# Rescheduling weight prefetch, query and score order, gate batches, gathers and tail gating in the fused FoX, stick-breaking and PEER block

A Trainium2 kernel in raw Bass, reviewed for correctness before it was run.

## The reference

~~~python
import math
import jax, jax.numpy as jnp
from jax import lax
import numpy as np
D_MODEL = 2048
BATCH = 1
SEQ = 512
DEPTH = 1
CHUNK = 64
Q_BLOCK = 128
HEAD_DIM = 128
N_FOX_HEADS = 8
N_SB_HEADS = 8
D_FOX = N_FOX_HEADS * HEAD_DIM
D_SB = N_SB_HEADS * HEAD_DIM
D_MIX = D_FOX + D_SB
D_IN = 4 * D_FOX + 3 * D_SB + N_FOX_HEADS
N_KEYS = 128
N_EXPERTS = N_KEYS * N_KEYS
PEER_HEADS = 8
PEER_TOPK = 16
PEER_DKEY = 256
PEER_HALF = PEER_DKEY // 2
PEER_TOK_BLOCK = 128
EPS = 1e-6
kernel_name = "fox_stickbreak_peer_hybrid_block"
def rmsnorm(x, g):
    xf = x.astype(jnp.float32)
    r = lax.rsqrt(jnp.mean(xf * xf, axis=-1, keepdims=True) + EPS)
    return (xf * r).astype(x.dtype) * g
def fox_block(q_blk, k_ctx, v_ctx, c_q, c_k, t0):
    logits = jnp.einsum('bhqd,bhkd->bhqk', q_blk, k_ctx,
                        preferred_element_type=jnp.float32) * (HEAD_DIM ** -0.5)
    logits = logits + c_q[..., :, None] - c_k[..., None, :]
    tq = t0 + jnp.arange(q_blk.shape[2])
    tk = jnp.arange(k_ctx.shape[2])
    mask = tk[None, :] <= tq[:, None]
    logits = jnp.where(mask, logits, -jnp.inf)
    p = jax.nn.softmax(logits, axis=-1)
    return jnp.einsum('bhqk,bhkd->bhqd', p.astype(v_ctx.dtype), v_ctx)
def stick_breaking_block(q_blk, k_ctx, v_ctx, t0):
    z = jnp.einsum('bhqd,bhkd->bhqk', q_blk, k_ctx,
                   preferred_element_type=jnp.float32) * (HEAD_DIM ** -0.5)
    tq = t0 + jnp.arange(q_blk.shape[2])
    tk = jnp.arange(k_ctx.shape[2])
    mask = tk[None, :] < tq[:, None]
    log_beta = jax.nn.log_sigmoid(z)
    log_1mb = jnp.where(mask, jax.nn.log_sigmoid(-z), 0.0)
    suffix = lax.cumsum(log_1mb, axis=3, reverse=True) - log_1mb
    a = jnp.where(mask, jnp.exp(log_beta + suffix), 0.0)
    return jnp.einsum('bhqk,bhkd->bhqd', a.astype(v_ctx.dtype), v_ctx)
def hybrid_mixer(xn, w_in, b_forget, q_norm_g, k_norm_g, w_out):
    B, S, _ = xn.shape
    proj = xn @ w_in
    def heads(t, n_heads):
        return t.reshape(B, S, n_heads, HEAD_DIM).transpose(0, 2, 1, 3)
    o = 0
    q_f = rmsnorm(heads(proj[..., o:o + D_FOX], N_FOX_HEADS), q_norm_g); o += D_FOX
    k_f = rmsnorm(heads(proj[..., o:o + D_FOX], N_FOX_HEADS), k_norm_g); o += D_FOX
    v_f = heads(proj[..., o:o + D_FOX], N_FOX_HEADS); o += D_FOX
    gate_f = jax.nn.sigmoid(proj[..., o:o + D_FOX]); o += D_FOX
    q_s = heads(proj[..., o:o + D_SB], N_SB_HEADS); o += D_SB
    k_s = heads(proj[..., o:o + D_SB], N_SB_HEADS); o += D_SB
    v_s = heads(proj[..., o:o + D_SB], N_SB_HEADS); o += D_SB
    f_logit = proj[..., o:o + N_FOX_HEADS].astype(jnp.float32) + b_forget
    log_f = jax.nn.log_sigmoid(f_logit)
    c = jnp.cumsum(log_f, axis=1).transpose(0, 2, 1)
    fox_out, sb_out = [], []
    for i in range(S // Q_BLOCK):
        t0 = i * Q_BLOCK
        end = t0 + Q_BLOCK
        fox_out.append(fox_block(q_f[:, :, t0:end], k_f[:, :, :end], v_f[:, :, :end],
                                 c[:, :, t0:end], c[:, :, :end], t0))
        sb_out.append(stick_breaking_block(q_s[:, :, t0:end], k_s[:, :, :end],
                                           v_s[:, :, :end], t0))
    fox = jnp.concatenate(fox_out, axis=2).transpose(0, 2, 1, 3).reshape(B, S, D_FOX)
    sb = jnp.concatenate(sb_out, axis=2).transpose(0, 2, 1, 3).reshape(B, S, D_SB)
    mixed = jnp.concatenate([fox * gate_f, sb], axis=-1)
    return mixed @ w_out
def peer_ffn(xn, w_pq, sub_keys, u, v):
    B, S, D = xn.shape
    T = B * S
    xt = xn.reshape(T, D)
    q = (xt @ w_pq).reshape(T, PEER_HEADS, 2, PEER_HALF)
    s = jnp.einsum('thcd,hcnd->thcn', q, sub_keys,
                   preferred_element_type=jnp.float32)
    s1, i1 = lax.top_k(s[:, :, 0], PEER_TOPK)
    s2, i2 = lax.top_k(s[:, :, 1], PEER_TOPK)
    cand = (s1[..., :, None] + s2[..., None, :]).reshape(T, PEER_HEADS, PEER_TOPK * PEER_TOPK)
    cidx = (i1[..., :, None] * N_KEYS + i2[..., None, :]).reshape(T, PEER_HEADS, PEER_TOPK * PEER_TOPK)
    top_s, pos = lax.top_k(cand, PEER_TOPK)
    idx = jnp.take_along_axis(cidx, pos, axis=-1)
    g = jax.nn.softmax(top_s, axis=-1).astype(xn.dtype)
    n_blk = T // PEER_TOK_BLOCK
    E = PEER_HEADS * PEER_TOPK
    def block(args):
        xb, ib, gb = args
        ub = u[ib]
        h = jax.nn.gelu(jnp.einsum('ted,td->te', ub, xb), approximate=False)
        vb = v[ib]
        return jnp.einsum('te,ted->td', gb * h, vb)
    out = lax.map(block, (xt.reshape(n_blk, PEER_TOK_BLOCK, D),
                          idx.reshape(n_blk, PEER_TOK_BLOCK, E),
                          g.reshape(n_blk, PEER_TOK_BLOCK, E)))
    return out.reshape(B, S, D)
def setup_inputs(seed: int = 0) -> dict:
    key = jax.random.key(seed)
    ks = jax.random.split(key, 14)
    f32 = jnp.float32
    nrm = lambda k, shape, scale: jax.random.normal(k, shape, f32) * scale
    return {
        "x": jax.random.normal(ks[0], (BATCH, SEQ, D_MODEL), f32),
        "attn_norm_g": 1.0 + nrm(ks[1], (DEPTH, D_MODEL), 0.02),
        "w_in": nrm(ks[2], (DEPTH, D_MODEL, D_IN), D_MODEL ** -0.5),
        "b_forget": 3.0 + nrm(ks[3], (DEPTH, N_FOX_HEADS), 0.5),
        "q_norm_g": 1.0 + nrm(ks[4], (DEPTH, HEAD_DIM), 0.02),
        "k_norm_g": 1.0 + nrm(ks[5], (DEPTH, HEAD_DIM), 0.02),
        "w_out": nrm(ks[6], (DEPTH, D_MIX, D_MODEL), D_MIX ** -0.5),
        "ffn_norm_g": 1.0 + nrm(ks[7], (DEPTH, D_MODEL), 0.02),
        "w_peer_q": nrm(ks[8], (DEPTH, D_MODEL, PEER_HEADS * PEER_DKEY), D_MODEL ** -0.5),
        "peer_sub_keys": nrm(ks[9], (DEPTH, PEER_HEADS, 2, N_KEYS, PEER_HALF), PEER_HALF ** -0.5),
        "peer_u": nrm(ks[10], (DEPTH, N_EXPERTS, D_MODEL), D_MODEL ** -0.5),
        "peer_v": nrm(ks[11], (DEPTH, N_EXPERTS, D_MODEL), PEER_HEADS ** -0.5),
    }
def reference(x, attn_norm_g, w_in, b_forget, q_norm_g, k_norm_g, w_out,
              ffn_norm_g, w_peer_q, peer_sub_keys, peer_u, peer_v):
    h = x
    for l in range(DEPTH):
        xn = rmsnorm(h, attn_norm_g[l])
        h = h + hybrid_mixer(xn, w_in[l], b_forget[l], q_norm_g[l], k_norm_g[l], w_out[l])
        hn = rmsnorm(h, ffn_norm_g[l])
        h = h + peer_ffn(hn, w_peer_q[l], peer_sub_keys[l], peer_u[l], peer_v[l])
    return h
_drawn_inputs = setup_inputs
def setup_inputs(seed=0):
    import zlib
    import numpy as np
    out = dict(_drawn_inputs(seed))
    spreads = {}
    factors = {'q_norm_g': 7.606, 'k_norm_g': 6.608}
    for name, (base, spread) in spreads.items():
        noise = np.random.default_rng([zlib.crc32(name.encode()), seed]).standard_normal(out[name].shape)
        drawn = base * np.exp(spread * noise) if base else spread * noise
        out[name] = __import__('jax').numpy.asarray(drawn.astype(out[name].dtype))
    for name, factor in factors.items():
        out[name] = (out[name] * factor).astype(out[name].dtype)
    return out
~~~

## The kernel before

This version passed the check below.

Parts that the change does not touch are left out, as marked.

~~~python
from contextlib import ExitStack
import concourse.bass as bass
from concourse import mybir
F32 = mybir.dt.float32
F32R = mybir.dt.float32r
BF16 = mybir.dt.bfloat16
U32 = mybir.dt.uint32
ALU = mybir.AluOpType
ACT = mybir.ActivationFunctionType
AX = mybir.AxisListType
P = 128
T = 512
D = 2048
TB = T // P
KC = D // P
HD = 128
NFOX = 8
NSB = 8
HEADS = NFOX + NSB
PH = 8
TOPK = 16
NKEYS = 128
GRP = 4
NGRP = NKEYS // GRP
CH = D // 512
LAG = 9
DB = TB - 1
TD = DB * P
NMAIN = NGRP - LAG
GT = 32
NGC = TD // GT
SLOTS = PH * TOPK
TILES0, TILES = 6, 10
GM = 5
GTAIL = (2, 1)
G_TAIL0 = GM * NMAIN
EPS = 1e-6
SCALE = float(HD) ** -0.5
LOWEST = -3.0e38
MASKED = -1.0e30
N_FOX = 1
N_SB = N_FOX + 4 * NFOX
N_OUT = N_SB + 3 * NSB
N_PQ = N_OUT + CH * (HEADS // 4)
N_PRO = N_PQ + 2 * PH
N_MAIN = N_PRO + GRP * LAG
N_TAIL = N_MAIN + 2 * GRP * NMAIN
N_END = N_TAIL + GRP * LAG
assert TILES0 + DB * TILES == GRP * LAG
assert G_TAIL0 + (LAG // 2) * sum(GTAIL) + 1 == SLOTS
M_PQ = N_OUT
M_PRO = M_PQ + 2 * PH
M_MAIN = M_PRO + GRP * LAG
TOPK_STEPS = 21
FOX_OFF = [P * i * (i + 1) // 2 for i in range(TB + 1)]
COL_OFF = [0]
for _j in range(TB):
    COL_OFF.append(COL_OFF[-1] + P * (TB - _j))
TRI = FOX_OFF[TB]
def build(nc, x, attn_g, w_in, b_forget, q_g, k_g, w_out, ffn_g, ffn_row, w_pq, sub_keys, u, v, u_rows,
          v_rows, out):
    ctx = ExitStack()
    with ctx:
        def sb(name, shape, dt=F32):
            return ctx.enter_context(nc.sbuf_tensor(name, shape, dt))
        def sem(name):
            return ctx.enter_context(nc.semaphore(name))
        score_dram = nc.dram_tensor("score_scratch", [TB, P, 2 * PH * NKEYS], F32, kind="Internal").ap()
        gate_dram = nc.dram_tensor("gate_scratch", [NGC, P, NKEYS * GT], F32, kind="Internal").ap()
        act_dram = nc.dram_tensor("act_scratch", [NKEYS, P, TD], F32, kind="Internal").ap()
# ... lines 71 to 125 left out
        gate_piece = at(0, NKEYS * GT)
        s_cur = at(4096, 2048)
        o_ = 6144
        top_v = at(o_, 256).rearrange("p (h c k) -> p h c k", h=PH, c=2)
# ... lines 130 to 144 left out
        banks = [ctx.enter_context(nc.psum_tensor(f"bank{b}", [P, 512], F32)) for b in range(8)]
        gemm_bank = [banks[4], banks[5]]
        CHUNK_BANKS = [[banks[6], banks[7], banks[4], banks[5]], banks[0:4]]
        DENSE_BANKS = [[banks[6], banks[7], banks[3]], banks[0:3]]
        score_dram_j = score_dram.rearrange("b p (j n) -> j p b n", n=NKEYS)
        gate_groups = gate_dram.rearrange("c p (g n) -> g p c n", n=GRP * GT)
        act_groups = act_dram.rearrange("(g e) p t -> g p e t", e=GRP)
# ... lines 152 to 198 left out
        score_done = sem("score_done")
        score_out = sem("score_out")
        score_stored = [sem(f"score_stored{s}") for s in range(2)]
        cur_loaded = sem("cur_loaded")
        topk_step = sem("topk_step")
        diff_done = sem("diff_done")
        gexp_done = sem("gexp_done")
# ... lines 206 to 230 left out
        block = ctx.enter_context(nc.Block())
        def load(sp, k, src, i=0, stride=0):
            s = k % 2
            if isinstance(i, int) and k + stride * i < 2:
                pass
            else:
                sp.wait_ge(lo_done, k - 1 + stride * i)
            sp.dma_start(raw[s][:], src).then_inc(raw_loaded[s], 16)
        def split_hi(act, k, i=0, stride=0):
            s = k % 2
            act.wait_ge(raw_loaded[s], 16 * (k // 2 + 1) + 8 * stride * i)
            if not (isinstance(i, int) and k + stride * i < 2):
                act.wait_ge(unit_done, k - 1 + stride * i)
            nc.scalar.activation(wh[s][:], raw[s][:], ACT.Copy).then_inc(hi_done, 1)
        def split_lo(pool, k, i=0, stride=0):
            s = k % 2
            pool.wait_ge(hi_done, k + 1 + stride * i)
            nc.gpsimd.tensor_tensor(wl[s][:], raw[s][:], wh[s][:].bitcast(F32),
                                    ALU.subtract).then_inc(lo_done, 1)
        def gemm(pe, k, m, i=0, stride=0, mstride=0, width=T, between=None):
            s, b = k % 2, m % 2
            w_h = wh[s][:].rearrange("p (c e) -> p c e", e=P)
            w_l = wl[s][:].rearrange("p (c e) -> p c e", e=P)
            pe.wait_ge(lo_done, k + 1 + stride * i)
            if not (isinstance(i, int) and m + mstride * i < 2):
                pe.wait_ge(freed[b], m // 2 + (mstride // 2) * i)
            dst = gemm_bank[b][:, 0:width]
            for c in range(KC):
                nc.tensor.matmul(dst, w_h[:, c], xh[:, c, 0:width], start=(c == 0), stop=False)
                nc.tensor.matmul(dst, w_h[:, c], xl[:, c, 0:width], start=False, stop=False)
                last = nc.tensor.matmul(dst, w_l[:, c], xh[:, c, 0:width], start=False,
                                        stop=(c == KC - 1))
                if c == KC - 1:
                    last.then_inc(unit_done, 1)
                if between is not None and c % 4 == 3:
                    between(c // 4)
        def chunk_unit(pe, k, set_, first, final, a_hi, a_lo, prev, i=0, stride=0):
            s = k % 2
            w_h = wh[s][:].rearrange("p (e n) -> p e n", e=GRP)
            w_l = wl[s][:].rearrange("p (e n) -> p e n", e=GRP)
            pe.wait_ge(lo_done, k + 1 + stride * i)
            for e in range(GRP):
                for tb, bank in enumerate(set_):
                    rows_ = slice(tb * P, tb * P + P)
                    begin = first and e == 0
                    end = final and e == GRP - 1
                    if begin:
                        prev(tb)
                    nc.tensor.matmul(bank[:], a_hi(e)[:, rows_], w_h[:, e], start=begin, stop=False)
                    nc.tensor.matmul(bank[:], a_hi(e)[:, rows_], w_l[:, e], start=False, stop=False)
                    mm = nc.tensor.matmul(bank[:], a_lo(e)[:, rows_], w_h[:, e], start=False, stop=end)
                    if end and tb < len(set_) - 1:
                        mm.then_inc(chunk_done, 1)
            mm.then_inc(unit_done, 1)
        def add_chunk(dve, k, done, c, set_, i=0, stride=0, dstride=0):
            for tb, bank in enumerate(set_):
                if tb < len(set_) - 1:
                    dve.wait_ge(chunk_done, done + tb + 1 + dstride * i)
                else:
                    dve.wait_ge(unit_done, k + 1 + stride * i)
                dst = acc[:, tb, c * 512:(c + 1) * 512] if isinstance(c, int) else \
                    acc[:, tb, bass.ds(c * 512, 512)]
                nc.vector.tensor_tensor(dst, bank[:], dst, ALU.add).then_inc(chunk_out, 1)
# ... lines 294 to 318 left out
        def norm_dve(dve, z):
            def scale_rows(tb):
# ... lines 321 to 324 left out
                if tb >= 2:
                    dve.wait_ge(turned, 16 * z + 4 * (tb - 1))
                nc.vector.tensor_scalar(rows[tb % 2], acc[:, tb, :], stat[:, 8 + tb:9 + tb], None,
                                        ALU.mult).then_inc(row_scaled, 1)
            def gain(n):
# ... lines 330 to 349 left out
            for n in range(16):
                if n < 15:
                    gain(n + 1)
                rest(n)
                if n % 4 == 3 and n // 4 + 2 < TB:
                    scale_rows(n // 4 + 2)
        def norm_pe(pe, z):
# ... lines 357 to 368 left out
        def zero(n):
            return isinstance(n, int) and n <= 0
        def wait_from(eng, s, n):
            if not zero(n):
                eng.wait_ge(s, n)
        def wait_apart(eng, s, n):
            if isinstance(n, int):
                wait_from(eng, s, n)
                return
# ... lines 378 to 390 left out
        def mixed_at(h):
            if isinstance(h, int):
                return mixed[:, h * T:(h + 1) * T]
            return mixed[:, bass.ds(h * T, T)]
        @block.sync
        def _(sp):
            for tb in range(TB):
                sp.dma_start(acc[:, tb, :], x[tb * P:(tb + 1) * P, :]).then_inc(x_loaded, 16)
            sp.dma_start(gains[:, 0, :], attn_g).then_inc(const_loaded, 16)
            sp.dma_start(gains[:, 1, :], ffn_g).then_inc(const_loaded, 16)
            sp.dma_start(qk_gain[:, 0:1], q_g).then_inc(const_loaded, 16)
            sp.dma_start(qk_gain[:, 1:2], k_g).then_inc(const_loaded, 16)
            sp.dma_start(bf[:], b_forget).then_inc(const_loaded, 16)
            for n in range(3):
                load(sp, n, w_in[n])
            with sp.Fori(0, (N_OUT - 3) // 2) as i:
                for k in (3, 4):
                    load(sp, k, w_in[i * 2 + k], i, 2)
            load(sp, N_OUT, w_out[0])
            load(sp, N_OUT + 1, w_out[1])
            for tb in range(TB):
                sp.wait_ge(mix_lo, tb + 1)
                sp.dma_start(acc[:, tb, :], x[tb * P:(tb + 1) * P, :]).then_inc(x_loaded, 16)
            sp.dma_start(gain_row, ffn_row.partition_broadcast(P)).then_inc(const_loaded, 16)
            with sp.Fori(0, 7) as i:
                for k in (2, 3):
                    load(sp, N_OUT + k, w_out[i * 2 + k], i, 2)
            load(sp, N_PQ, w_pq[0])
            load(sp, N_PQ + 1, w_pq[1])
            sp.wait_ge(xl_done, 32)
            sp.dma_start(keysT, sub_keys).then_inc(keys_loaded, 16)
            def store_scores(j0, i=0):
                j = j0 + 2 * i
                sp.wait_ge(score_out, j + 1)
                sp.dma_start(score_dram_j[j], s_out[j0 % 2].rearrange("p (b n) -> p b n", b=TB)
                             ).then_inc(score_stored[j0 % 2], 16)
            with sp.Fori(0, 7) as i:
                for k in (2, 3):
                    load(sp, N_PQ + k, w_pq[i * 2 + k], i, 2)
                    store_scores(k - 2, i)
            load(sp, N_PRO, u[0])
            store_scores(14)
            load(sp, N_PRO + 1, u[1])
            store_scores(15)
            def store_h(et, m, slot, i=0, ms=0):
                evacuated(sp, m, i, ms)
                sp.dma_start(act_dram[et], h_out[slot]).then_inc(h_stored[slot], 16)
            for s in range(2):
                sp.wait_ge(score_stored[s], 16 * PH)
            sp.sem_inc(gate_stored, 16)
            for s in range(2):
                sp.sem_inc(h_stored[s], 16)
            sp.sem_inc(gather_used, 2)
            sp.wait_ge(xtok_done, 1)
            sp.dma_start(s_cur, score_dram[TB - 1]).then_inc(cur_loaded, 16)
            for k in range(TILES0):
                load(sp, N_PRO + k + 2, u[k + 2])
                store_h(k, M_PRO + k, k % 2)
            sp.wait_ge(topk_step, TOPK_STEPS)
            sp.dma_start(s_cur, score_dram[0]).then_inc(cur_loaded, 16)
            with sp.Fori(0, DB) as t:
                for j in range(TILES):
                    k = TILES0 + j
                    if j >= TILES - 3:
                        q = j - (TILES - 3)
                        sp.wait_ge(gate_out, t * 32 + 8 * q + 10)
                        sp.dma_start(gate_dram[t * 4 + q], gate_piece).then_inc(gate_stored, 16)
                    load(sp, N_PRO + k + 2, u[t * TILES + (k + 2)], t, TILES)
                    store_h(t * TILES + k, M_PRO + k, k % 2, t, TILES)
                sp.wait_ge(topk_step, t * TOPK_STEPS + 2 * TOPK_STEPS)
                sp.dma_start(s_cur, score_dram[t + 1]).then_inc(cur_loaded, 16)
                sp.wait_ge(gate_out, t * 32 + 34)
                sp.dma_start(gate_dram[t * 4 + 3], gate_piece).then_inc(gate_stored, 16)
            def load_group(g):
                for s in range(2):
                    sp.wait_ge(h_stored[s], g * 32 + 48)
                sp.dma_start(h_grp.rearrange("p (e t) -> p e t", e=GRP), act_groups[g]).then_inc(grp_loaded, 16)
                sp.dma_start(g_grp.rearrange("p (c n) -> p c n", c=NGC), gate_groups[g]).then_inc(grp_loaded, 16)
            sp.wait_ge(gate_stored, 16 * NGC + 16)
            sp.wait_ge(chosen_done, 1 + DB)
            sp.wait_ge(cur_loaded, 16 * (2 + DB))
            load_group(0)
            def main_sp(g, last):
                for k in range(8):
                    kk = k + 2
                    if kk < 4:
                        src = u[g * 4 + (GRP * LAG + kk)]
                    elif kk < 8:
                        src = v[g * 4 + (kk - 4)]
                    elif not last:
                        src = u[g * 4 + (GRP * (LAG + 1) + kk - 8)]
                    else:
                        src = v[g * 4 + 4 + (kk - 8)]
                    load(sp, N_MAIN + kk, src, g, 8)
                    if k < 4:
                        store_h(g * 4 + (GRP * LAG + k), M_MAIN + k, k % 2, g, 4)
# ... lines 487 to 492 left out
            def tail_sp(i, r):
                sp.wait_ge(w_lo, i * 8 + 4 * (NMAIN + r + 1))
                load_group(i * 2 + (NMAIN + 1 + r))
                for c in range(CH):
                    load(sp, N_TAIL + 4 * r + c + 2, v[i * 8 + (4 * NMAIN + 4 * r + c + 2)], i, 8)
            with sp.Fori(0, LAG // 2) as i:
                tail_sp(i, 0)
                tail_sp(i, 1)
            for n in range(2, CH):
                load(sp, N_END - CH + n, v[CH * NGRP - CH + n])
            out_t = out.rearrange("(b p) d -> p b d", p=P)
            for c in range(CH):
# ... lines 505 to 511 left out
        def _(pool):
# ... lines 513 to 538 left out
            nc.gpsimd.tensor_copy(ident_b, ident[:]).then_inc(const_ready, 1)
            with pool.Fori(0, N_PRO // 2) as i:
                split_lo(pool, 0, i, 2)
                split_lo(pool, 1, i, 2)
            split_lo(pool, N_PRO - 1)
            split_lo(pool, N_PRO)
            with pool.Fori(0, (N_MAIN - N_PRO) // 2) as i:
                split_lo(pool, N_PRO + 1, i, 2)
                split_lo(pool, N_PRO + 2, i, 2)
            def gather(table, idx, j, q, i=0, qs=0):
                wait_apart(pool, gather_used, q + 1 + qs * i)
                nc.gpsimd.indirect_dma_start(
                    out=rows_g[q % 2], out_offset=None, in_=table,
                    in_offset=bass.IndirectOffsetOnAxis(ap=idx[:, j:j + 1], axis=0)
                ).then_inc(gathered[q % 2], 16)
            def group_gathers(ns, q0, grp, i=0, qs=0, gs=0):
                def issue(j):
                    if j == 0:
                        wait_apart(pool, idx_u_ready, grp + 1 + gs * i)
                    if j == ns:
                        wait_apart(pool, idx_v_ready, grp + 1 + gs * i)
                    gather(u_rows if j < ns else v_rows, idx_u if j < ns else idx_v, j % ns, q0 + j, i, qs)
                return issue
            pool.wait_ge(gate_stored, 16 * NGC + 16)
            first = group_gathers(GM, 0, 0)
            first(0)
            def main_pool(g, nxt):
                mine = group_gathers(GM, 0, 0, g, 2 * GM, 1)
                for k in range(8):
                    split_lo(pool, N_MAIN + k + 1, g, 8)
                    for j in [(1, 2), (3,), (4,), (5,), (6,), (7,), (8,), (9,)][k]:
                        mine(j)
                nxt(0)
            with pool.Fori(0, NMAIN - 1) as g:
                main_pool(g, group_gathers(GM, 2 * GM, 1, g, 2 * GM, 1))
            main_pool(NMAIN - 1, group_gathers(GTAIL[0], 2 * G_TAIL0, NMAIN))
            def tail_pool(i, nxt):
                q0 = 2 * G_TAIL0
                even = group_gathers(GTAIL[0], q0, NMAIN, i, 6, 2)
                odd = group_gathers(GTAIL[1], q0 + 4, NMAIN + 1, i, 6, 2)
                for c in range(CH):
                    split_lo(pool, N_TAIL + c + 1, i, 8)
                    if c < CH - 1:
                        even(c + 1)
                odd(0)
                split_lo(pool, N_TAIL + CH + 1, i, 8)
                odd(1)
                for c in range(1, CH):
                    split_lo(pool, N_TAIL + CH + c + 1, i, 8)
# ... lines 588 to 599 left out
        def _(act):
# ... lines 601 to 635 left out
            def fox_act(h, p):
                if p is not None:
                    gate_act(p)
                split_hi(act, 2, h, 4)
                if p is not None:
                    exp_act(p)
                else:
# ... lines 643 to 649 left out
                rms_act(h)
            fox_act(0, None)
            fox_act(1, 0)
            with act.Fori(2, NFOX) as h:
# ... lines 654 to 671 left out
            def stick_pair_act(i, peeled):
                for r in range(2):
                    k = N_SB + 3 * r
                    s = i * 2 + r
                    if peeled and r == 0:
                        gate_act(NFOX - 1)
                        split_hi(act, k + 1)
# ... lines 679 to 691 left out
            with act.Fori(1, NSB // 2) as i:
                stick_pair_act(i, False)
            value_act(N_OUT - 1)
            softplus_act(NSB - 1)
            act.wait_ge(unit_done, N_OUT)
            def mix_split(k):
                act.wait_ge(mixed_done, 4 * k + 4)
# ... lines 699 to 702 left out
            for k in (1, 2, 3):
                mix_split(k)
            with act.Fori(0, N_PQ - N_OUT >> 1) as i:
                split_hi(act, N_OUT + 1, i, 2)
                split_hi(act, N_OUT + 2, i, 2)
            act.wait_ge(chunk_out, 8 + 16)
            norm_act(act, 1)
            def query_out(k, m, i=0):
                act.wait_ge(unit_done, k + 1 + 2 * i)
                nc.scalar.activation(qp[(m - M_PQ) % 2], gemm_bank[m % 2][:],
                                     ACT.Copy).then_inc(freed[m % 2], 1)
            def query_slot(j, i, first):
                if not first:
                    act.wait_ge(score_done, 2 * i + j - 1)
                query_out(N_PQ + j, M_PQ + j, i)
            split_hi(act, N_PQ + 1)
            act.wait_ge(xtok_done, 1)
            query_slot(0, 0, True)
            split_hi(act, N_PQ + 2)
            query_slot(1, 0, True)
            with act.Fori(1, PH) as i:
                for j in (0, 1):
                    split_hi(act, N_PQ + j + 1, i, 2)
                    query_slot(j, i, False)
            def gelu_act(k, m, slot, et, i=0, ks=0, ets=0):
# ... lines 728 to 733 left out
            for k in range(TILES0):
                if k:
                    gelu_act(N_PRO + k - 1, M_PRO + k - 1, (k - 1) % 2, k - 1)
                split_hi(act, N_PRO + k + 1)
            weight_exp(1)
            with act.Fori(0, DB) as t:
                for j in range(TILES):
                    k = TILES0 + j
                    gelu_act(N_PRO + k - 1, M_PRO + k - 1, (k - 1) % 2, k - 1, t, TILES, TILES)
# ... lines 743 to 797 left out
        def _(dve):
# ... lines 799 to 811 left out
            def prob_dve(p):
# ... lines 813 to 816 left out
                for i in range(TB):
                    dve.wait_ge(rsum_inv, p * 4 + i + 1)
                    nc.vector.tensor_scalar(fox_at(prob, i), fox_at(prob, i), fox_stat[:, 8 + i:9 + i],
                                            None, ALU.mult).then_inc(prob_done, 1)
            def vtok_dve(a):
                dve.wait_ge(vt_done, a + 1)
# ... lines 823 to 827 left out
            def gate_dve(p):
                dve.wait_ge(freed[0], p * 2 + 3)
                nc.vector.tensor_scalar(gT, gT, 1.0, None, ALU.add).then_inc(gate_step, 1)
                dve.wait_ge(gate_step, p * 2 + 1)
                nc.vector.reciprocal(gT, gT).then_inc(gate_step, 1)
# ... lines 833 to 835 left out
            def decay_dve(h):
                wait_from(dve, logits_done, h * 4)
                pick = sel[:, h:h + 1] if isinstance(h, int) else sel[:, bass.ds(h, 1)]
                nc.vector.tensor_scalar(cl[0:PH], csum, pick, None, ALU.mult)
                nc.vector.tensor_scalar(cr[32:32 + PH], csum, pick, None, ALU.mult).then_inc(c_ready, 1)
            def rms_dve(h):
                for c, buf in enumerate((q_sq, k_sq)):
# ... lines 843 to 933 left out
            def score_out_dve(j, i=0):
                dve.wait_ge(score_done, i * 2 + j + 1)
                if not isinstance(i, int):
                    dve.wait_ge(score_stored[j], i * 16)
                nc.vector.tensor_copy(s_out[j], banks[j][:]).then_inc(score_out, 1)
            score_out_dve(0)
            score_out_dve(1)
            with dve.Fori(1, PH) as i:
                score_out_dve(0, i)
                score_out_dve(1, i)
            def choice_dve(nth, t=None):
                count = [0]
                def step(ins):
                    count[0] += 1
                    ins.then_inc(topk_step, 1)
                    wait_apart(dve, topk_step, nth * TOPK_STEPS + count[0])
                halves = [(h, c) for h in range(PH) for c in range(2)]
                def s_of(h, c):
                    return s_cur[:, (2 * h + c) * NKEYS:(2 * h + c + 1) * NKEYS]
                wait_apart(dve, cur_loaded, nth * 16 + 16)
                for r in range(2):
                    e = slice(8 * r, 8 * r + 8)
# ... lines 956 to 961 left out
                    if r == 0:
                        for h, c in halves:
                            last = nc.vector.match_replace(s_of(h, c), top_v[:, h, c, e], s_of(h, c), LOWEST)
                        step(last)
                cand = s_cur.rearrange("p (h a b) -> p h a b", h=PH, a=TOPK)
                cand_of = [s_cur[:, 256 * h:256 * h + 256] for h in range(PH)]
                best_h = best.rearrange("p (h k) -> p h k", h=PH)
                weight_h = weight.rearrange("p (h k) -> p h k", h=PH)
# ... lines 970 to 985 left out
                nc.vector.tensor_tensor(weight_h, best_h, best_h[:, :, 0:1].broadcast_to([P, PH, TOPK]),
                                        ALU.subtract).then_inc(diff_done, 1)
                nc.vector.tensor_scalar(pos2[:, 0:128], pos, 4, None, ALU.logical_shift_right)
                nc.vector.tensor_scalar(pos2[:, 128:256], pos, 15, None, ALU.bitwise_and)
                step(nc.vector.tensor_copy(top_if, top_i.rearrange("p h c k -> p (h c k)")))
                step(nc.vector.tensor_copy(pos2f, pos2))
                look = s_cur.rearrange("p (h k j) -> p h k j", h=PH, k=TOPK)
                look_s = s_cur.rearrange("p (s j) -> p s j", j=TOPK)
                idx_f = top_if.rearrange("p (h c k) -> p h c k", h=PH, c=2)
                for c in range(2):
# ... lines 996 to 1003 left out
                step(nc.vector.reciprocal(gsum[:, PH:2 * PH], gsum[:, 0:PH]))
                assert count[0] == TOPK_STEPS, count[0]
                gate_of = g_wt[:] if t is None else slots[:, 2, :]
                gate_ins = nc.vector.tensor_tensor(gate_of.rearrange("p (h k) -> p h k", h=PH), weight_h,
                                                   gsum[:, PH:2 * PH].unsqueeze(2).broadcast_to([P, PH, TOPK]),
                                                   ALU.mult)
                if t is None:
                    gate_ins.then_inc(gwt_done, 1)
                    nc.vector.scalar_tensor_tensor(out=g_idx[:], in0=slots[:, 0, :], scalar=float(NKEYS),
# ... lines 1013 to 1048 left out
            def slots_of(buf, s0, ns, i, ss):
                s = i * ss + s0
                return buf[:, s:s + ns] if isinstance(s, int) else buf[:, bass.ds(s, ns)]
            def set_idx(idx, ready, s0, ns, i=0, ss=0):
                nc.vector.tensor_copy(idx[:, 0:ns], slots_of(g_idx, s0, ns, i, ss)).then_inc(ready, 1)
# ... lines 1054 to 1071 left out
            set_idx(idx_u, idx_u_ready, 0, GM)
            def tail_mult(i, r):
                gate_mult(i * 2 + (NMAIN + r))
            def tail_rest(i, r):
                b = 4 * (r % 2)
                gate_rest(i * 2 + (NMAIN + r), lambda j: xh[:, b + j, 0:TD], lambda j: xl[:, b + j, 0:TD])
            def main_dve(g, last):
# ... lines 1079 to 1092 left out
                else:
                    set_idx(idx_u, idx_u_ready, GM, GM, g, GM)
                coefs(0, GM, 0, g, GM, 1)
                r(0)
                for c in range(CH):
                    if last and c == 2:
                        tail_mult(0, 0)
                    chunk(c)
                    if last and c == 2:
                        tail_rest(0, 0)
                    r(c + 1)
            with dve.Fori(0, NMAIN - 1) as g:
                main_dve(g, False)
            main_dve(NMAIN - 1, True)
            def tail_dve(i, r, next_ns):
                ns, s0 = GTAIL[r], G_TAIL0 + r * GTAIL[0]
                q0 = 2 * s0
                set_idx(idx_v, idx_v_ready, s0, ns, i, 3)
                dot(0, q0, i, 6)
                tail_mult(i, r + 1)
                tail_rest(i, r + 1)
                if ns > 1:
                    dot(1, q0 + 1, i, 6)
                set_idx(idx_u, idx_u_ready, s0 + ns, next_ns, i, 3)
                for c in range(CH):
                    if c == 2:
                        coefs(s0, ns, NMAIN + r, i, 3, 2)
                    if 2 <= c < ns + 2:
                        add_row(c - 2, q0 + ns + c - 2, i, 6)
                    add_chunk(dve, N_TAIL + 4 * r + c, 12 + 8 * (NMAIN + r) + 2 * c, c, DENSE_BANKS[c % 2], i,
                              8, 16)
            with dve.Fori(0, LAG // 2 - 1) as i:
                tail_dve(i, 0, GTAIL[1])
                tail_dve(i, 1, GTAIL[0])
            tail_dve(LAG // 2 - 1, 0, GTAIL[1])
            tail_dve(LAG // 2 - 1, 1, 1)
            s0, q0 = SLOTS - 1, 2 * SLOTS - 2
            set_idx(idx_v, idx_v_ready, s0, 1)
# ... lines 1131 to 1137 left out
        def _(pe):
            pe.wait_ge(const_ready, 1)
            norm_pe(pe, 0)
            pe.wait_ge(xl_done, 16)
            gemm(pe, 0, 0)
            def sumsq_pe(h):
                for c, buf in enumerate((q_sq, k_sq)):
# ... lines 1145 to 1180 left out
            def fox_pe(h, p):
                if p is not None:
                    logits_pe(p)
                gemm(pe, 1, 1, h, 4, 4)
                if p is not None:
                    vturn_pe(p, 3, p, 4)
                gemm(pe, 2, 2, h, 4, 4)
                if p is not None:
                    pturn_pe(p)
                gemm(pe, 3, 3, h, 4, 4)
                if p is not None:
                    out_pe(p, pt_out, p * 4 + 4)
                sumsq_pe(h)
                gemm(pe, 4, 4, h, 4, 4)
            fox_pe(0, None)
            fox_pe(1, 0)
            with pe.Fori(2, NFOX) as h:
                fox_pe(h, h - 1)
            def z_pe(s, k, i=0):
                evacuated(pe, k, i, 6)
                evacuated(pe, k + 1, i, 6)
                if isinstance(s, int) and s == 0:
                    pe.wait_ge(pt_out, 4 * NFOX)
                else:
# ... lines 1205 to 1218 left out
            def stick_pair_pe(i, peeled):
                for r in range(2):
                    k = N_SB + 3 * r
                    s = i * 2 + r
                    if peeled and r == 0:
                        logits_pe(NFOX - 1)
                        gemm(pe, k, k)
                        vturn_pe(NFOX - 1, 3, NFOX - 1, 4)
                        pturn_pe(NFOX - 1)
                        gemm(pe, k + 1, k + 1)
                        out_pe(NFOX - 1, pt_out, 4 * NFOX)
                        gemm(pe, k + 2, k + 2)
                    else:
                        z_pe(s - 1, k - 3, i)
                        gemm(pe, k, k, i, 6, 6)
                        vturn_pe(s + (NFOX - 1), k - 1, i, 6)
                        tri_pe(s - 1)
                        gemm(pe, k + 1, k + 1, i, 6, 6)
                        out_pe(s + (NFOX - 1), at_done, s * 4)
                        gemm(pe, k + 2, k + 2, i, 6, 6)
            stick_pair_pe(0, True)
            with pe.Fori(1, NSB // 2) as i:
                stick_pair_pe(i, False)
            z_pe(NSB - 1, N_OUT - 3)
            vturn_pe(HEADS - 1, N_OUT - 1)
            tri_pe(NSB - 1)
            out_pe(HEADS - 1, at_done, 4 * NSB)
            with pe.Fori(0, 2) as w:
                for r in range(2):
                    for q in range(4):
                        pe.wait_ge(mix_lo, q + 1)
                        chunk_unit(pe, N_OUT + 4 * r + q, CHUNK_BANKS[r], q == 0, q == 3,
                                   lambda e: xh[:, 4 * q + e, :], lambda e: xl[:, 4 * q + e, :],
                                   lambda tb: pe.wait_ge(chunk_out, w * 8 + 4 * r + tb + 1), w, 8)
            norm_pe(pe, 1)
            pe.wait_ge(xl_done, 32)
            def score_pe(j, i=0):
                evacuated(pe, M_PQ + j, i, 2)
                if not isinstance(i, int):
                    pe.wait_ge(score_out, i * 2 + (j - 1))
                b = j % 2
                for tb in range(TB):
                    n = i * 2 + j
                    mm = nc.tensor.matmul(banks[b][:, tb * P:(tb + 1) * P], qp[b][:, tb * P:(tb + 1) * P],
                                          keysT[:, n, :], start=True, stop=True)
                mm.then_inc(score_done, 1)
            gemm(pe, N_PQ, M_PQ)
            pe.wait_ge(keys_loaded, 16)
            score_pe(0)
            gemm(pe, N_PQ + 1, M_PQ + 1)
            score_pe(1)
            with pe.Fori(1, PH) as i:
                for j in range(2):
                    gemm(pe, N_PQ + j, M_PQ + j, i, 2, 2)
                    score_pe(j, i)
            for k in range(TILES0):
                gemm(pe, N_PRO + k, M_PRO + k, width=TD)
            def gate_batch(t, b):
                pe.wait_ge(hot_done, t * 32 + b + 1)
                pe.wait_ge(gate_out, t * 32 + b + 1)
                for n in range(4):
                    mm = nc.tensor.matmul(banks[6 + b % 2][:, n * P:(n + 1) * P],
                                          gh[:, (b % 2) * 512 + n * P:(b % 2) * 512 + (n + 1) * P].bitcast(F32),
                                          hot_gate[b % 2][:, n * P:(n + 1) * P], start=True, stop=True)
                mm.then_inc(gate_done, 1)
            with pe.Fori(0, DB) as t:
                for j in range(TILES):
                    q = j - (TILES - 4)
                    if q == 0:
                        pe.wait_ge(slots_done, t + 1)
                        for a in range(3):
                            mm = nc.tensor.transpose(banks[0][:, a * P:(a + 1) * P], slots[:, a, :], ident[:])
                        mm.then_inc(slots_turned, 1)
                    def between(part):
                        for b in ((), (0, 1), (2, 3, 4), (5, 6, 7))[part]:
                            gate_batch(t, 8 * q + b)
                    gemm(pe, N_PRO + TILES0 + j, M_PRO + TILES0 + j, t, TILES, TILES, TD,
                         between if q >= 0 else None)
            pe.wait_ge(gate_out, DB * 32 + 2)
            def v_chunk(k, d, c, a_hi, a_lo, i, stride, dstride):
                chunk_unit(pe, k, DENSE_BANKS[c % 2], True, True, a_hi, a_lo,
                           lambda tb: pe.wait_ge(chunk_out, 19 + 3 * d + tb + 3 * dstride * i), i, stride)
            with pe.Fori(0, NMAIN) as g:
                for k in range(GRP):
                    gemm(pe, N_MAIN + k, M_MAIN + k, g, 8, 4, TD)
                pe.wait_ge(w_lo, g * 4 + 4)
                for c in range(CH):
                    v_chunk(N_MAIN + GRP + c, c, c, lambda e: gh[:, e * TD:(e + 1) * TD],
                            lambda e: gl[:, e * TD:(e + 1) * TD], g, 8, 4)
            def tail_pe(i, r):
                pe.wait_ge(w_lo, i * 8 + 4 * (NMAIN + r + 1))
                w = 4 * (r % 2)
                for c in range(CH):
# ... lines 1312 to 1317 left out
_INS = ["x", "attn_g", "w_in", "b_forget", "q_g", "k_g", "w_out", "ffn_g", "ffn_row", "w_pq",
        "sub_keys", "u", "v", "u_rows", "v_rows"]
def kernel(x, attn_norm_g, w_in, b_forget, q_norm_g, k_norm_g, w_out, ffn_norm_g, w_peer_q,
# ... lines 1321 to 1335 left out
    data = {
# ... lines 1337 to 1341 left out
        "k_g": arr(k_norm_g)[0].reshape(P, 1),
        "w_out": np.ascontiguousarray(arr(w_out)[0].reshape(4, 4, P, CH, 512).transpose(3, 0, 2, 1, 4)
                                      ).reshape(-1, P, D),
        "ffn_g": np.ascontiguousarray(arr(ffn_norm_g)[0].reshape(KC, P).T),
        "ffn_row": arr(ffn_norm_g)[0],
        "w_pq": units(arr(w_peer_q)[0]),
        "sub_keys": np.ascontiguousarray(arr(peer_sub_keys)[0].reshape(2 * PH, NKEYS, P).transpose(2, 0, 1)),
        "u": np.ascontiguousarray(arr(peer_u)[0].reshape(NKEYS, P, KC, P).transpose(0, 3, 2, 1)
# ... lines 1350 to 1357 left out
    for name in _INS:
        a = np.ascontiguousarray(data[name])
        arrays[f"in_{name}"] = a
        args.append(nc.dram_tensor(f"in_{name}", a.shape, mybir.dt.from_np(a.dtype), kind="ExternalInput").ap())
    args.append(nc.dram_tensor("out_y", (T, D), F32, kind="ExternalOutput").ap())
# ... lines 1363 to 1367 left out
~~~

## The change

The change keeps the arithmetic and moves work so that engines wait less on each other. The sync queue fetches weight units earlier in the output projection and query phases, and it reloads `s_cur` as soon as the top-k steps release it. The tensor engine runs one query gemm ahead of the score matmuls and spreads the gate batches more finely through a gemm. Pool gathers are redistributed among the low-part splits, and the tail starts the next group's gate product before its first dot.

~~~diff
--- before.py
+++ after.py
@@ -261,10 +261,10 @@
                 last = nc.tensor.matmul(dst, w_l[:, c], xh[:, c, 0:width], start=False,
                                         stop=(c == KC - 1))
                 if c == KC - 1:
                     last.then_inc(unit_done, 1)
-                if between is not None and c % 4 == 3:
-                    between(c // 4)
+                if between is not None and c % 2 == 1:
+                    between(c // 2)
         def chunk_unit(pe, k, set_, first, final, a_hi, a_lo, prev, i=0, stride=0):
             s = k % 2
             w_h = wh[s][:].rearrange("p (e n) -> p e n", e=GRP)
             w_l = wl[s][:].rearrange("p (e n) -> p e n", e=GRP)
@@ -407,14 +407,16 @@
                 for k in (3, 4):
                     load(sp, k, w_in[i * 2 + k], i, 2)
             load(sp, N_OUT, w_out[0])
             load(sp, N_OUT + 1, w_out[1])
+            load(sp, N_OUT + 2, w_out[2])
+            load(sp, N_OUT + 3, w_out[3])
             for tb in range(TB):
                 sp.wait_ge(mix_lo, tb + 1)
                 sp.dma_start(acc[:, tb, :], x[tb * P:(tb + 1) * P, :]).then_inc(x_loaded, 16)
             sp.dma_start(gain_row, ffn_row.partition_broadcast(P)).then_inc(const_loaded, 16)
-            with sp.Fori(0, 7) as i:
-                for k in (2, 3):
+            with sp.Fori(0, 6) as i:
+                for k in (4, 5):
                     load(sp, N_OUT + k, w_out[i * 2 + k], i, 2)
             load(sp, N_PQ, w_pq[0])
             load(sp, N_PQ + 1, w_pq[1])
             sp.wait_ge(xl_done, 32)
@@ -423,15 +425,19 @@
                 j = j0 + 2 * i
                 sp.wait_ge(score_out, j + 1)
                 sp.dma_start(score_dram_j[j], s_out[j0 % 2].rearrange("p (b n) -> p b n", b=TB)
                              ).then_inc(score_stored[j0 % 2], 16)
-            with sp.Fori(0, 7) as i:
-                for k in (2, 3):
+            load(sp, N_PQ + 2, w_pq[2])
+            with sp.Fori(0, 6) as i:
+                for k in (3, 4):
                     load(sp, N_PQ + k, w_pq[i * 2 + k], i, 2)
-                    store_scores(k - 2, i)
+                    store_scores(k - 3, i)
+            load(sp, N_PQ + 15, w_pq[15])
+            store_scores(12)
             load(sp, N_PRO, u[0])
+            store_scores(13)
+            load(sp, N_PRO + 1, u[1])
             store_scores(14)
-            load(sp, N_PRO + 1, u[1])
             store_scores(15)
             def store_h(et, m, slot, i=0, ms=0):
                 evacuated(sp, m, i, ms)
                 sp.dma_start(act_dram[et], h_out[slot]).then_inc(h_stored[slot], 16)
@@ -455,11 +461,12 @@
                         q = j - (TILES - 3)
                         sp.wait_ge(gate_out, t * 32 + 8 * q + 10)
                         sp.dma_start(gate_dram[t * 4 + q], gate_piece).then_inc(gate_stored, 16)
                     load(sp, N_PRO + k + 2, u[t * TILES + (k + 2)], t, TILES)
+                    if j == TILES - 4:
+                        sp.wait_ge(topk_step, t * TOPK_STEPS + 2 * TOPK_STEPS)
+                        sp.dma_start(s_cur, score_dram[t + 1]).then_inc(cur_loaded, 16)
                     store_h(t * TILES + k, M_PRO + k, k % 2, t, TILES)
-                sp.wait_ge(topk_step, t * TOPK_STEPS + 2 * TOPK_STEPS)
-                sp.dma_start(s_cur, score_dram[t + 1]).then_inc(cur_loaded, 16)
                 sp.wait_ge(gate_out, t * 32 + 34)
                 sp.dma_start(gate_dram[t * 4 + 3], gate_piece).then_inc(gate_stored, 16)
             def load_group(g):
                 for s in range(2):
@@ -565,9 +572,9 @@
             def main_pool(g, nxt):
                 mine = group_gathers(GM, 0, 0, g, 2 * GM, 1)
                 for k in range(8):
                     split_lo(pool, N_MAIN + k + 1, g, 8)
-                    for j in [(1, 2), (3,), (4,), (5,), (6,), (7,), (8,), (9,)][k]:
+                    for j in ((1,), (2,), (3, 4), (5,), (6,), (7, 8), (9,), ())[k]:
                         mine(j)
                 nxt(0)
             with pool.Fori(0, NMAIN - 1) as g:
                 main_pool(g, group_gathers(GM, 2 * GM, 1, g, 2 * GM, 1))
@@ -1107,10 +1114,10 @@
             def tail_dve(i, r, next_ns):
                 ns, s0 = GTAIL[r], G_TAIL0 + r * GTAIL[0]
                 q0 = 2 * s0
                 set_idx(idx_v, idx_v_ready, s0, ns, i, 3)
+                tail_mult(i, r + 1)
                 dot(0, q0, i, 6)
-                tail_mult(i, r + 1)
                 tail_rest(i, r + 1)
                 if ns > 1:
                     dot(1, q0 + 1, i, 6)
                 set_idx(idx_u, idx_u_ready, s0 + ns, next_ns, i, 3)
@@ -1253,25 +1260,27 @@
             norm_pe(pe, 1)
             pe.wait_ge(xl_done, 32)
             def score_pe(j, i=0):
                 evacuated(pe, M_PQ + j, i, 2)
-                if not isinstance(i, int):
-                    pe.wait_ge(score_out, i * 2 + (j - 1))
+                wait_from(pe, score_out, i * 2 + (j - 1))
                 b = j % 2
                 for tb in range(TB):
                     n = i * 2 + j
                     mm = nc.tensor.matmul(banks[b][:, tb * P:(tb + 1) * P], qp[b][:, tb * P:(tb + 1) * P],
                                           keysT[:, n, :], start=True, stop=True)
                 mm.then_inc(score_done, 1)
             gemm(pe, N_PQ, M_PQ)
+            gemm(pe, N_PQ + 1, M_PQ + 1)
             pe.wait_ge(keys_loaded, 16)
-            score_pe(0)
-            gemm(pe, N_PQ + 1, M_PQ + 1)
-            score_pe(1)
-            with pe.Fori(1, PH) as i:
+            for j in range(2):
+                score_pe(j)
+                gemm(pe, N_PQ + 2 + j, M_PQ + 2 + j)
+            with pe.Fori(1, PH - 1) as i:
                 for j in range(2):
-                    gemm(pe, N_PQ + j, M_PQ + j, i, 2, 2)
                     score_pe(j, i)
+                    gemm(pe, N_PQ + 2 + j, M_PQ + 2 + j, i, 2, 2)
+            score_pe(0, PH - 1)
+            score_pe(1, PH - 1)
             for k in range(TILES0):
                 gemm(pe, N_PRO + k, M_PRO + k, width=TD)
             def gate_batch(t, b):
                 pe.wait_ge(hot_done, t * 32 + b + 1)
@@ -1289,9 +1298,9 @@
                         for a in range(3):
                             mm = nc.tensor.transpose(banks[0][:, a * P:(a + 1) * P], slots[:, a, :], ident[:])
                         mm.then_inc(slots_turned, 1)
                     def between(part):
-                        for b in ((), (0, 1), (2, 3, 4), (5, 6, 7))[part]:
+                        for b in ((), (), (0,), (1,), (2,), (3,), (4, 5), (6, 7))[part]:
                             gate_batch(t, 8 * q + b)
                     gemm(pe, N_PRO + TILES0 + j, M_PRO + TILES0 + j, t, TILES, TILES, TD,
                          between if q >= 0 else None)
             pe.wait_ge(gate_out, DB * 32 + 2)
~~~

## The check

The check is the build for the chip, then a run in the instruction-level simulator with its race detector on. The run must end, and the outputs must be finite and agree with the reference within bounds. The ways it can end:

A. it passes
B. a data race: two accesses to the same memory (SBUF, PSUM or DRAM) that nothing orders, a PSUM bank conflict among them
C. a semaphore race: a wait that different increments can meet, or an increment or clear that is not ordered with a wait and can change what the wait sees
D. deadlock or hang: instructions wait on each other for ever, whether the build finds the cycle, the simulator stops, or the run times out
E. NaN or inf turns up in an output or on the way
F. wrong values: finite, but they differ from the reference by more than the check allows
G. a read of memory that was never written or still holds another tile's data, or an access out of bounds
H. the build refuses the kernel: no space, an operand or instruction that the hardware rules do not allow, or a check of the builder such as low-precision accumulation
I. the chip stops the program with an error

## The review, before the run

**Gathers in `main_pool` (highest risk).** All of 1..9 are issued, in order. Gathers 8 and 9 now precede a split they used to follow.
- Gather 8 follows `split_lo(+6)` and needs row 6 used, which is `r(1)` after `chunk(0)`, so unit +4. `split_hi(+6)` already waited for `unit_done` to cover unit +4.
- Gather 9 follows `split_lo(+7)` and needs `r(2)`, so unit +5. `split_hi(+7)` already waited for that.
- `nxt(0)` needs `r(3)`, so unit +6, and `split_lo(+8)` implies it.
- Gathers 2 and 3 now come after splits +2 and +3. This would hang only if the scalar engine, before `split_hi(+2)` or `split_hi(+3)`, waited for vector work queued behind dot 2 or dot 3. Those lines are not shown. This is the place that deserves the least trust.

**Tail.** `tail_mult(i, r + 1)` now precedes `dot(0)`, so that dot waits for the group load. Number the steps s.
- The load needs `w_lo` of group NMAIN+s, produced in step s-1. It also needs sync past load N_TAIL+4s+1, so `split_lo(N_TAIL+4s-1)`.
- For s=0 that split is in the last `main_pool`. For s=1 it follows `even(2)`, which needs only step 0's dot 0. For s=2 it follows `odd(1)`, which needs step 0's row 1 and step 1's `set_idx`. None needs step s's own dot.
- The `xh`/`xl` half being rewritten was last read by step s-1. Its `add_chunk` waited on `unit_done` earlier in vector order.

**Query and score order.** Gemms 73, 74, then 75, 76, then i=1..6 giving 77..88: sixteen. Scores are 0, 1, 2..13, 14, 15.
- Score n waits for query n's evacuation. `score_pe(0, PH - 1)` with stride 2 lands on m=71.
- `wait_from(pe, score_out, i * 2 + (j - 1))` gives -1 and 0 (skipped), then n-1, so a bank is reused only after its copy.
- Query n writes `qp[n%2]` after `score_done >= n-1`. Score n-2 precedes gemm n on the tensor queue.
- Gemm n+2 needs query n evacuated through `freed`, and score n before it already waited for that.

**Query loads.** `w_pq[2]`, then 3..14 in six trips, then 15: complete. Load n+4 follows store n, while gemm n+4 follows score n+2, so there is no cycle. Stores 0..11 are in the loop and 12..15 after it. `s_out` parity and the final `16*PH` hold. Load 90 sits before store 14 and needs only `split_lo(88)`.

**Output loads.** 57..60, then 61..72 in six trips. Load 60 waits for `split_lo(58)`, which follows the `mix_split` calls on the scalar queue. Those need `mixed_done`, not the reloaded `x`. The reload still waits on `mix_lo`, so it is delayed but not blocked.

**`s_cur` reload.** The wait value t*21+42 and the load count are unchanged; the final `cur_loaded` is still 80.
- The wait sits after the load of unit k+2 and before `store_h` of tile 12. That store already needs the gemm held behind `slots_done`, so the wait closes no cycle.
- The pre-loop reload after step 21 uses the same release. `s_cur` occupies 4096..6143, apart from `gate_piece`. Views in unshown lines leave a little doubt.

**Gate batches.** Eight parts for `c // 2` cover batches 0..7 once each, in order.
- Only batch 5 moves from after the gemm's last matmul to before it. It needs batch 3 evacuated, which hangs only if that evacuation waits behind this gemm's own gelu. Sync's thresholds suggest whole pieces are evacuated per tile.
- These matmuls use banks 6 and 7 and the open group uses 4 or 5. The Trainium skill's PSUM page limits a start's clearing to its own bank, so the partial sum survives.

**Numerics, shapes and uninitialised reads.** Operands, accumulation order and index ranges are unchanged. All loads and stores remain covered.

Chances: A 0.80, B 0.05, C 0.02, D 0.08, E 0.01, F 0.02, G 0.01, H 0.01, I 0.00.

Forecast: A.

## The result

The version passed the check.

## Which parts matter

Each of these was run through the same check:

- the change without its part at lines 265 to 266 (from `if between is not None and c % 4 == 3:`) of the kernel before: deadlocked ("DeadlockException: Deadlock detected! / simulate(): machine quiescent with 12 timeline(s) still parked — deadlock: /   core 0 I-1881: parked on SemWait { wait: SyncWait { sync_type: semaphore, id: 161, ant_name: Some("gate_done"), wait_mode: sem_ge_reg, wait_value: None, wait_reg: Some("Activation_tmp_1878") }, receive_overhead_ns: 8 }")
- the change without its part at lines 427 to 461 (from `with sp.Fori(0, 7) as i:`) of the kernel before: passed the check
- the change without its part at lines 1111 to 1258 (from `dot(0, q0, i, 6)`) of the kernel before: failed with a data race ("PsumBankConflict: PSUM bank conflict (core 0): PE WRITE(bank0) and the earlier DVE READ(bank0) both use PSUM bank 0, partitions 0-31, and nothing orders them: the earlier instruction is DVE instruction #433 and engine PE is only synchronized with DVE instructions through #432. Two engines may not access one 2048-byte PSUM bank within the same 32-partition quadrant at the same time, reads included and whether or not their bytes overlap (here partitions 0-127 on DVE and 0-127 on PE): the bank is one single-ported RAM per partition and the hardware does not")

## Why

The full change passes. The runs with parts left out show two places where it would otherwise have broken.

**Score banks.** Score n writes bank n % 2, and the vector engine copies it out with `nc.vector.tensor_copy(s_out[j], banks[j][:]).then_inc(score_out, 1)`.
- The old guard, `if not isinstance(i, int):`, skipped the wait whenever the trip was a Python integer. That was right while only the first two scores were peeled.
- The new order also peels the last pair, `score_pe(0, PH - 1)` and `score_pe(1, PH - 1)`, with i = 7.
- `wait_from(pe, score_out, i * 2 + (j - 1))` goes by value. Scores 0 and 1 give -1 and 0 and skip. Scores 14 and 15 wait for 13 and 14, so scores 12 and 13 have been copied first.

With lines 1111 to 1258 left out, the old guard meets the new order, and the check reports "PE WRITE(bank0) and the earlier DVE READ(bank0)". By count this fits score 14 against the copy of score 12. Score 13 had waited for 12 copies, so the copy of score 12 is the first one the tensor engine had not seen. The same part also reverts the `tail_mult` move, so the run does not separate the two. The dense units' bank reuse printed in `v_chunk` has its own waits on `chunk_out` (most of the body of `tail_pe` is left out), which makes the guard the likely cause.

**Gate batches.** The step in `gemm` and the list in `between` must agree. `c % 2 == 1` gives eight parts, and the list has eight entries naming batches 0 to 7 once each.

With lines 265 to 266 left out, only parts 0 to 3 run, which are `(), (), (0,), (1,)`. In code order:
- The tensor engine issues two batches in one gemm. Its next batch is number 8, in the following gemm, behind waits on `hot_done` and on `gate_out` at 9 (first trip).
- The scalar engine, which the report shows parked on `gate_done`, would then need a third batch that no instruction issues there; the count it waits for is in a register and is not printed.

The final wait `DB * 32 + 2` suggests that `gate_out` starts two ahead, so two evacuations would leave it at 4. The tensor engine's own parking place is not printed. The opposite mismatch, eight parts against the old four-entry list, would index past the tuple while the kernel is built (not run).

**Query loads and the `s_cur` reload.** Leaving out lines 427 to 461 still passes. The old and the new sync order both fit the new tensor order. In the new one, load n+4 follows store n, while gemm n+4 follows score n+2, so neither waits for the other's successor. The moved reload keeps its wait, `t * TOPK_STEPS + 2 * TOPK_STEPS`. Dropping that wait could let the DMA overwrite `s_cur` while the top-k steps still use it (not run).

**Query buffers.** Query n writes `qp[n % 2]` after `act.wait_ge(score_done, 2 * i + j - 1)`, which is n-1. Score n-2 precedes gemm n on the tensor queue, so running one gemm ahead does not remove the order.

**Gathers and tail.** Gathers 1 to 9 are all issued, in order, and `nxt(0)` still follows. `tail_mult` now precedes `dot(0)`, and the counts find no dependence of the group load on that dot. Both rest on the full pass.

**Not settled.** The early `w_out` loads, the gather list and the new `tail_mult` position were not left out on their own. No run shows how much slack they have.

## On a chip

The PSUM page of the Trainium skill says that a bank collision on trn2 raises an error and can give wrong data, so the `score_out` order matters there too. By the skill's DMA page, an intermediate count on a semaphore shared by DMAs in flight does not tell which data has landed. The four `x` loads share `x_loaded`, its waits are left out, and nothing shown says whether the simulator models this or whether the new order is faster.

## The review in hindsight

The forecast was right. The runs bear out two of its steps. The first was "gives -1 and 0 (skipped), then n-1, so a bank is reused only after its copy". The second was "Eight parts for `c // 2` cover batches 0..7 once each, in order".

The ranking was weaker. The gathers were called the highest risk and the score wait got one bullet. Yet the run without the part that holds that wait is the one that raced. The review never said why the guard had to change: `score_pe(0, PH - 1)` passes an integer, so the old `isinstance` test would have skipped a needed wait. That was visible in the diff, and it would have explained why the chance for B was low.

The doubt over gathers 2 and 3 was fair, since the scalar lines are left out. The full pass closes it for this version without showing the margin.

## What to carry to other kernels

When trips are peeled off the end of a loop, check every guard that treats a Python integer index as "first trip". The peeled last trips can still reuse banks and then need their waits, so test the wait value rather than the index's type. When a callback's step and the table it indexes change together, count that every entry is issued exactly once. In the run without lines 265 to 266, the table was cut short and the consumer stayed parked for ever.
